# A change to a kernel

A Trainium2 kernel in raw Bass. Each change is traced through the code before it is run; then its result is given, and at the end why.

## The inputs

From the reference program:

~~~python
D_MODEL = 1024
BATCH = 1
SEQ = 512
DEPTH = 2
DEC_BATCH = 8
DEC_SEQ = 1
PAST_LEN = 1024
PAGE_SIZE = 128
N_MIXERS = 2
N_CONV_LAYERS = (DEPTH + 1) // 2
N_ATTN_LAYERS = DEPTH // 2
SC_WIDTH = 3
GROUPS = ((128, 1), (512, 4), (2048, 16))
N_GROUPS = len(GROUPS)
H_SLOT = 8
HEAD_DIM = 64
ATTN_WIDTH = H_SLOT * HEAD_DIM
QKV_WIDTH = N_GROUPS * 3 * ATTN_WIDTH
N_BUCKETS = 32
MAX_DISTANCE = 2048
QB = 128
D_FF = 2816
FFN_CONV_WIDTH = 3
EPS = 1e-6
SCALE = HEAD_DIM ** -0.5
NEG = -1e30
kernel_name = 'hybrid_shortconv_dilated_swa_convffn_step'
_drawn_inputs = setup_inputs
def setup_inputs(seed: int = 0) -> dict:
    key = jax.random.key(seed)
    ks = jax.random.split(key, 24)
    def nrm(k, shape, scale):
        return scale * jax.random.normal(k, shape, jnp.float32)
    buf = [min(win, PAST_LEN) for win, _ in GROUPS]
    return {
        'x_prompt': nrm(ks[0], (BATCH, SEQ, D_MODEL), 1.0),
        'x_sample': nrm(ks[1], (DEC_BATCH, DEC_SEQ, D_MODEL), 1.0),
        'state_sc_conv': nrm(ks[2], (N_CONV_LAYERS, DEC_BATCH, SC_WIDTH - 1, D_MODEL), 1.0),
        'cache_kv_d1': nrm(ks[3], (N_ATTN_LAYERS, DEC_BATCH, buf[0], 2, H_SLOT, HEAD_DIM), 1.0),
        'cache_kv_d4': nrm(ks[4], (N_ATTN_LAYERS, DEC_BATCH, buf[1], 2, H_SLOT, HEAD_DIM), 1.0),
        'cache_kv_d16': nrm(ks[5], (N_ATTN_LAYERS, DEC_BATCH, buf[2], 2, H_SLOT, HEAD_DIM), 1.0),
        'state_ffn_conv': nrm(ks[6], (DEPTH, DEC_BATCH, FFN_CONV_WIDTH - 1, D_FF), 1.0),
        'norm_mix': 1.0 + nrm(ks[7], (DEPTH, D_MODEL), 0.02),
        'norm_ffn': 1.0 + nrm(ks[8], (DEPTH, D_MODEL), 0.02),
        'sc_w_in': nrm(ks[9], (N_CONV_LAYERS, D_MODEL, 3 * D_MODEL), D_MODEL ** -0.5),
        'sc_conv_w': nrm(ks[10], (N_CONV_LAYERS, SC_WIDTH, D_MODEL), SC_WIDTH ** -0.5),
        'sc_w_out': nrm(ks[11], (N_CONV_LAYERS, D_MODEL, D_MODEL), D_MODEL ** -0.5),
        'attn_w_qkv': nrm(ks[12], (N_ATTN_LAYERS, D_MODEL, QKV_WIDTH), D_MODEL ** -0.5),
        'attn_q_norm': 1.0 + nrm(ks[13], (N_ATTN_LAYERS, HEAD_DIM), 0.02),
        'attn_k_norm': 1.0 + nrm(ks[14], (N_ATTN_LAYERS, HEAD_DIM), 0.02),
        'attn_w_out': nrm(ks[15], (N_ATTN_LAYERS, ATTN_WIDTH, D_MODEL), ATTN_WIDTH ** -0.5),
        'rel_bias': nrm(ks[16], (N_BUCKETS, N_GROUPS * H_SLOT), 0.5),
        'ffn_w_gate': nrm(ks[17], (DEPTH, D_MODEL, D_FF), D_MODEL ** -0.5),
        'ffn_w_up': nrm(ks[18], (DEPTH, D_MODEL, D_FF), D_MODEL ** -0.5),
        'ffn_conv_w': nrm(ks[19], (DEPTH, FFN_CONV_WIDTH, D_FF), FFN_CONV_WIDTH ** -0.5),
        'ffn_conv_b': nrm(ks[20], (DEPTH, D_FF), 0.02),
        'ffn_w_down': nrm(ks[21], (DEPTH, D_FF, D_MODEL), D_FF ** -0.5),
    }
def setup_inputs(seed=0):
    import zlib
    import numpy as np
    out = dict(_drawn_inputs(seed))
    spreads = {}
    factors = {'attn_q_norm': 8.0, 'attn_k_norm': 4.128, 'ffn_conv_b': 5.049}
    for name, (base, spread) in spreads.items():
        noise = np.random.default_rng([zlib.crc32(name.encode()), seed]).standard_normal(out[name].shape)
        drawn = base * np.exp(spread * noise) if base else spread * noise
        out[name] = __import__('jax').numpy.asarray(drawn.astype(out[name].dtype))
    for name, factor in factors.items():
        out[name] = (out[name] * factor).astype(out[name].dtype)
    return out
~~~

## The kernel

This version passes the check below. Parts that the changes do not touch are left out, as marked.

~~~python
import math
from contextlib import ExitStack
import numpy as np
import concourse.bass as bass
from concourse import mybir
F32 = mybir.dt.float32
F32R = mybir.dt.float32r
ALU = mybir.AluOpType
ACT = mybir.ActivationFunctionType
AX_X = mybir.AxisListType.X
P = 128
D = 1024
DK = D // P
SEQ = 512
NS = 8
HALF = 260
HP = SEQ // 2
HS = NS // 2
FF = 2816
FK = FF // P
# ... lines 21 to 23 left out
NP_ = AW // P
# ... lines 25 to 35 left out
BIG = 3.0e38
EPS = 1e-6
SCALE = DH ** -0.5
NCLS = 4
# ... lines 40 to 46 left out
PC_MIX, PC_FFN, PC_SCW = 0, 2 * DK, 4 * DK
PC_L = (7 * DK, 7 * DK + 4 * FK)
NPC = 7 * DK + 8 * FK
# ... lines 50 to 55 left out
def bias_onehot():
    t = np.zeros((NB + 1, VW), np.float32)
    for g, off, n, top in ((0, 0, V0, SEQ - 1), (1, V0, 256, P - 1), (2, V0 + 256, 256, P - 1)):
        step = (1, 1, NCLS)[g]
# ... lines 60 to 74 left out
class Stage:
# ... lines 76 to 80 left out
    def chunk(self, it, c):
        return it * self.per_body + (self.chunk0 + c)
# ... lines 83 to 90 left out
class Chain:
    def __init__(self, eng, sem):
        self.eng, self.sem, self.base = eng, sem, 0
        self.it, self.per, self.local = 0, 0, 0
    def begin(self, it=0, per=0):
        self.it, self.per, self.local = it, per, 0
    def after(self, ins):
        ins.then_inc(self.sem, 1)
        self.local += 1
        self.eng.wait_ge(self.sem, self.it * self.per + (self.base + self.local))
# ... lines 101 to 103 left out
def build(nc, x_prompt, x_sample, state_sc, cache1, cache4, cache16, state_ffn, norm_mix, norm_ffn, sc_w_in,
# ... lines 105 to 113 left out
    with ExitStack() as ctx:
        def sb(name, shape, dt=F32):
            return ctx.enter_context(nc.sbuf_tensor(name, shape, dt))
        def sem(name):
            return ctx.enter_context(nc.semaphore(name))
        x = sb("x", [P, DK, 2, HALF])
        with ExitStack() as same:
            hh = same.enter_context(nc.sbuf_tensor("hh", [P, DK, 2, HALF], F32R))
            hl = same.enter_context(nc.sbuf_tensor("hl", [P, DK, 2, HALF], F32R))
        held = sb("held", [P, 2 * DK * 2 * HALF])
        r = sb("r", [P, 2, HALF])
        ssq = sb("ssq", [P, 2, HALF])
# ... lines 126 to 130 left out
        sv = sb("sv", [P, CO])
        sq = sv[:, 0:2 * HALF].rearrange("p (h n) -> p h n", h=2)
        y32 = sb("y32", [P, 2, HALF])
        t1 = sb("t1", [P, 2, HALF])
        params = sb("params", [P, NPC])
# ... lines 136 to 145 left out
        with ExitStack() as same:
            yh_r = same.enter_context(nc.sbuf_tensor("yh", [P, FK, 2, HALF], F32R))[:]
            yl_r = same.enter_context(nc.sbuf_tensor("yl", [P, FK, 2, HALF], F32R))[:]
        big = sb("big", [P, ACTB])
        yh = yh_r.bitcast(F32)
        NYT = NP_
# ... lines 152 to 164 left out
        pt = [attn(4 * P) for _ in range(2)]
# ... lines 166 to 177 left out
        acc = ctx.enter_context(nc.psum_tensor("acc", [P, 2, 2, 512], F32))
        M = ctx.enter_context(nc.psum_tensor("M", [P, 2, 512], F32))
        N = ctx.enter_context(nc.psum_tensor("N", [P, 2, 512], F32))
        chunk_loaded = [sem(f"chunk_loaded{s}") for s in range(4)]
        hi_done = sem("hi_done")
        split_done = sem("split_done")
        chunk_used = sem("chunk_used")
# ... lines 185 to 204 left out
        x_ready = sem("x_ready")
        h_ready = sem("h_ready")
        sq_ready = sem("sq_ready")
        hl_ready = sem("hl_ready")
        ssq_ready = sem("ssq_ready")
        ms_ready = sem("ms_ready")
        r_ready = sem("r_ready")
        u_ready = sem("u_ready")
# ... lines 213 to 237 left out
        pt_ready = sem("pt_ready")
        pt_kept = sem("pt_kept")
# ... lines 240 to 273 left out
        wo_used = sem("wo_used")
# ... lines 275 to 286 left out
        S_IN, S_OUT, S_GU0, S_DN0, S_QKV, S_WO, S_GU1, S_DN1 = stages
# ... lines 288 to 308 left out
        B0, B1 = acc[:, 1, 0], acc[:, 1, 1]
        OUT = slice(2 * P, 3 * P)
        wo_h = yh_r[:, NYT:NYT + 2].rearrange("p f h n -> p (f h n)")[:, 0:DK * P].rearrange("p (m n) -> p m n", m=DK)
        wo_l = yl_r[:, NYT:NYT + 2].rearrange("p f h n -> p (f h n)")[:, 0:DK * P].rearrange("p (m n) -> p m n", m=DK)
# ... lines 313 to 320 left out
        ytok = big[:, 0:4 * D].rearrange("p (s n) -> p s n", s=4)
        xs_c = big[:, 4 * D:4 * D + DK * NS].rearrange("p (k n) -> p k n", k=DK)
        ys_tok = big[0:NS, 5 * D:6 * D]
        OUT_ALL = 16 * (2 + 2 * 5 + 2 * NG + 9)
        PIECE = ((0, 1), (0, 2), (1, 1), (0, 3), (1, 2), (0, 4), (1, 4), (0, 6))
        def x_bank(m):
            return (M[:, 0], M[:, 1], N[:, 0], N[:, 1])[m % 4].rearrange("p (h n) -> p h n", h=2)
        def x_square(m):
# ... lines 329 to 334 stand in the diff
        @block.sync
        def _(sp):
            def load(st, it, c, w, k0, k1, col):
                g = st.chunk(it, c)
                sp.wait_ge(split_done, g + 1)
                sp.dma_start(wraw[:, c % 4, 0:k1 - k0, :], w[:, k0:k1, bass.ds(col, P)]) \
                    .then_inc(chunk_loaded[c % 4], 16)
            w = kmajor(sc_w_in[0])
# ... lines 343 to 544 left out
        def _(pool):
# ... lines 546 to 571 left out
        GAIN = (PC_MIX, PC_FFN, PC_MIX + DK, PC_FFN + DK)
# ... lines 573 to 580 left out
        def prompt(a):
            return a[:, :, 0:HP]
        def sample(a):
            return a[:, :, HP:HALF]
        u_prompt = u[:, 2:2 + SEQ].rearrange("p (h n) -> p h n", h=2)
        u_rows = u[:, 2 + SEQ:CW].rearrange("p (b w) -> p b w", w=3)
        u_new = u_rows[:, :, 2].rearrange("p (h n) -> p h n", h=2)
# ... lines 588 to 597 left out
        def _(act):
            ch = Chain(act, act_chain)
# ... lines 600 to 609 left out
            def step(st, it, c, last=False):
                g = st.chunk(it, c)
                act.wait_ge(chunk_used, g + 1)
                if last and c >= st.per_body - 2:
                    return
                for di, cc in ahead(st, c):
                    split_hi(st, it + di, cc)
            def gained(norm, m, n):
                act.wait_ge(x_ready, n + 1)
                c = GAIN[norm]
                if norm != 3:
                    act.wait_ge(ssq_ready, n + 1)
                nc.scalar.activation(hh[:, bass.ds(m, 1)], x[:, bass.ds(m, 1)], ACT.Copy,
                                     scale=params[:, bass.ds(m + c, 1)]).then_inc(h_ready, 1)
                if norm == 3:
                    act.wait_ge(ssq_ready, n + 1)
                nc.scalar.activation(sq, x[:, bass.ds(m, 1)].rearrange("p o h n -> p (o h) n"),
                                     ACT.Square).then_inc(sq_ready, 1)
# ... lines 628 to 631 left out
            def conv_act(v, f, hist, keep, nk, wcol, bcol):
# ... lines 633 to 638 left out
                if bcol is None:
                    nc.scalar.activation(cv[:], u[:, 0:CO], ACT.Copy,
                                         scale=params[:, bass.ds(f + wcol, 1)]).then_inc(c0_ready, 1)
                else:
                    nc.scalar.activation(cv[:], u[:, 0:CO], ACT.Identity, bias=params[:, bass.ds(f + bcol, 1)],
                                         scale=params[:, bass.ds(f + wcol, 1)]).then_inc(c0_ready, 1)
                k = newh[:, 0:18 * nk].rearrange("p (x f) -> p x f", f=nk)[:, :, bass.ds(f, 1)]
                nc.scalar.activation(k[:, 0:16].rearrange("p (b w) o -> p b (w o)", w=2), u_rows[:, :, 1:3], ACT.Copy)
                nc.scalar.activation(k[:, 16:18].rearrange("p w o -> p (w o)"), u[:, SEQ:SEQ + 2],
                                     ACT.Copy).then_inc(rows_kept, 1)
            def y_hi(n, slot):
                act.wait_ge(y_ready, n + 1)
                nc.scalar.activation(yh_r[:, bass.ds(slot, 1)].rearrange("p o h n -> p (o h) n"), y32[:],
                                     ACT.Copy).then_inc(yh_ready, 1)
            nc.scalar.preload_act_table_set("natural_log_exp_and_others")
            act.wait_ge(params_ready, 1)
            def x_high(m):
                act.wait_ge(xt_ready, m + 1)
                nc.scalar.activation(hh[:, m, :, 0:HP], x_bank(m), ACT.Copy,
                                     scale=params[:, PC_MIX + m:PC_MIX + m + 1]).then_inc(h_ready, 1)
            def x_copy(m):
                act.wait_ge(hl_ready, m + 1)
                nc.scalar.activation(x[:, m, :, 0:HP], x_bank(m), ACT.Copy).then_inc(x_odd, 1)
            x_high(0)
            act.wait_ge(chunk_loaded[0], 16)
            nc.scalar.activation(wh[0][:, 0:DK // 2], wraw[:, 0, 0:DK // 2], ACT.Copy).then_inc(hi_first, 1)
            x_high(1)
            nc.scalar.activation(wh[0][:, DK // 2:DK], wraw[:, 0, DK // 2:DK], ACT.Copy).then_inc(hi_done, 1)
# ... lines 667 to 677 left out
            for m in range(DK):
                if m >= 2:
                    act.wait_ge(ssq_ready, m)
# ... lines 681 to 684 left out
                nc.scalar.activation(x_square(m), x[:, m], ACT.Square).then_inc(sq_ready, 1)
# ... lines 686 to 688 left out
            for v in range(DK):
                it, j = v // 4, v % 4
                for c in range(3):
                    if v or c:
                        step(S_IN, it, 3 * j + c)
                if v == 0:
                    act.wait_ge(params_ready, 2)
                conv_act(v, v, hist_sc, newh, DK, PC_SCW, None)
                y_hi(v, v)
            ch.end()
            def ffn(layer, gu, dn, norm, v0, y0, x0, next_norm):
                nc.scalar.preload_act_table(ACT.Silu)
                pc = PC_L[layer]
                def gates(it, opened):
# ... lines 703 to 714 stand in the diff
                with act.Fori(layer, FK // 2) as it:
                    gates(it, False)
                ch.end(FK // 2)
                rows_out(layer)
                def down(it, last):
                    for c in range(12):
                        step(dn, it, c, last)
                        if c % 3 == 2 and next_norm is not None:
                            m = it * 4 + c // 3
                            gained(next_norm, m, m + x0)
# ... lines 725 to 758 left out
            ch.begin()
            rms(1)
            ch.end()
            act.wait_ge(vec_out, 48)
            ffn(0, S_GU0, S_DN0, 1, DK, DK, 2 * DK, 2)
            ch.begin()
            def exp_unit(n, h2):
                act.wait_ge(neg_ready, 2 * n + h2 + 1)
                nc.scalar.activation(lg[h2], lg[h2], ACT.Exp, bias=small[:, 8 * h2 + 1:8 * h2 + 2], scale=-1.0,
                                     accum_out=small[:, 8 * h2 + 2:8 * h2 + 3]).then_inc(e_ready, 1)
# ... lines 769 to 778 stand in the diff
                    act.wait_ge(norm_ready, q)
                ch.after(nc.scalar.activation(inv, N[:, :, 0:HALF], ACT.Ln, bias=small[:, 7:8]))
                nc.scalar.activation(inv, inv, ACT.Exp, scale=-0.5).then_inc(inv_ready, 1)
            def squares(q):
                act.wait_ge(qk_ready, q + 1)
                nc.scalar.activation(sq, qk_t[:, q % 2, :].rearrange("p (h n) -> p h n", h=2),
                                     ACT.Square).then_inc(qsq_ready, 1)
            def keep_kv(p, g):
# ... lines 787 to 789 left out
                nc.scalar.activation(kv_tok[:, p % 2, g].rearrange("p t k d -> p k t d"),
                                     N[:].rearrange("p k (t d) -> p k t d", t=4), ACT.Copy).then_inc(kv_kept, 1)
            def keep_queries(ps, bank):
# ... lines 793 to 795 left out
                nc.scalar.activation(row_q[:], bank[0:NG * NS, 0:P], ACT.Copy).then_inc(rowq_kept, 1)
            def pair_y(pair):
                act.wait_ge(o_kept, pair * NCLS + NCLS)
                dst = yh_r[:, pair, :, 0:HP]
                nc.scalar.activation(dst, o32[:].rearrange("p h n -> p (h n)")[:, 0:SEQ]
                                     .rearrange("p (h n) -> p h n", h=2), ACT.Copy).then_inc(yh_ready, 1)
            def sample_exp(ps):
                act.wait_ge(samp_m, ps + 1)
                nc.scalar.activation(se, sl, ACT.Exp, bias=small[0:W, 4:5], scale=-1.0,
                                     accum_out=small[0:W, 5:6]).then_inc(samp_e, 1)
            def keep_values(ps):
                act.wait_ge(samp_v, ps + 1)
                nc.scalar.activation(samp_out, B0[:, 0:2 * P], ACT.Copy).then_inc(samp_o, 1)
            def sample_y(ps):
                act.wait_ge(samp_t, ps + 1)
                for h2 in range(2):
                    s = slice(h2 * DH, h2 * DH + DH)
                    last = nc.scalar.activation(yh_r[s, ps, :, HP:HALF], sample_rows(s, h2), ACT.Copy)
                last.then_inc(ys_hi, 1)
# ... lines 815 to 840 left out
            p, n0 = NP_ - 1, (NP_ - 1) * NCLS
# ... lines 842 to 844 left out
            sample_y(p - 1)
            pair_y(p - 1)
            keep_kv(p, 2)
            for j in range(NCLS - 1):
                exp_unit(n0 + j, 0)
                step(S_WO, 0, 2 * j)
                exp_unit(n0 + j, 1)
                scale_unit(n0 + j)
                step(S_WO, 0, 2 * j + 1)
                pt_copies(n0 + j, N)
# ... lines 855 to 873 stand in the diff
            ffn(1, S_GU1, S_DN1, 3, DK + FK, DK + FK, 4 * DK, None)
            for i in (0, 1, 3, 5, None, 7):
                if i is None:
                    act.wait_ge(fin_ts, 1)
                    nc.scalar.activation(ys_tok[:, 0:D // 2], M[0:NS, 0, :], ACT.Copy).then_inc(fin_act, 1)
                else:
                    t, h2 = i % 4, i // 4
                    act.wait_ge(fin_t, i + 1)
                    nc.scalar.activation(ytok[:, t, h2 * D // 2:(h2 + 1) * D // 2], piece_bank(i),
                                         ACT.Copy).then_inc(fin_act, 1)
        @block.vector
        def _(dve):
            V = nc.vector
            ch = Chain(dve, dve_chain)
            def split_lo(st, it, c):
                dve.wait_ge(hi_done, st.chunk(it, c) + 1)
                k = split_tiles(st, it, c)
                V.tensor_tensor(wl[c % 2][:, 0:k], wraw[:, c % 4, 0:k], wh[c % 2][:, 0:k].bitcast(F32),
                                ALU.subtract).then_inc(split_done, 1)
            def splits(st, it, c, last=False):
                if last and c >= st.per_body - 2:
                    return
                for di, cc in ahead(st, c):
                    split_lo(st, it + di, cc)
            def gained(norm, m, n, last=False):
                hm = hh[:, bass.ds(m, 1)].rearrange("p o h n -> p (o h) n").bitcast(F32)
                xm = x[:, bass.ds(m, 1)].rearrange("p o h n -> p (o h) n")
                dve.wait_ge(h_ready, n + 1)
                V.scalar_tensor_tensor(out=hl[:, bass.ds(m, 1)].rearrange("p o h n -> p (o h) n"), in0=xm,
                                       scalar=params[:, bass.ds(m + GAIN[norm], 1)], in1=hm,
                                       op0=ALU.mult, op1=ALU.subtract).then_inc(hl_ready, 1)
                dve.wait_ge(sq_ready, n + 1)
                dve.wait_ge(ssq_ready, n + 1)
                V.tensor_tensor(ssq[:], ssq[:], sq, ALU.add).then_inc(ssq_ready, 1)
# ... lines 908 to 916 stand in the diff
                dve.wait_ge(chunk_used, st.chunk(it, c) + 1)
                V.tensor_tensor(xm, acc[:, par, :, 0:HALF], xm, ALU.add).then_inc(x_ready, 1)
                dve.wait_ge(x_ready, n + 1)
                dve.sem_inc(acc_free, 1)
            def taps(v, f, w1, w2):
                dve.wait_ge(c0_ready, v + 1)
                ch.after(V.scalar_tensor_tensor(out=cv[:], in0=u[:, 1:1 + CO], scalar=params[:, bass.ds(f + w1, 1)],
                                                in1=cv[:], op0=ALU.mult, op1=ALU.add))
                V.scalar_tensor_tensor(out=cv[:], in0=u[:, 2:2 + CO], scalar=params[:, bass.ds(f + w2, 1)],
                                       in1=cv[:], op0=ALU.mult, op1=ALU.add).then_inc(conv_done, 1)
            def y_lo(n, slot):
                dve.wait_ge(yh_ready, n + 1)
                V.tensor_tensor(yl_r[:, bass.ds(slot, 1)].rearrange("p o h n -> p (o h) n"), y32[:],
                                yh[:, bass.ds(slot, 1)].rearrange("p o h n -> p (o h) n"),
                                ALU.subtract).then_inc(yl_ready, 1)
                dve.wait_ge(yl_ready, n + 1)
            V.memset(small[:, 0:1], 0.0).then_inc(split_done, 4)
# ... lines 934 to 936 left out
            V.memset(ssq[:], 0.0).then_inc(ssq_ready, 1)
            V.memset(small[:, 6:7], 0.0).then_inc(acc_free, 2)
            dve.wait_ge(setup_t, 1)
            V.tensor_copy(params[:, 0:2 * DK], acc[:, 1, 0, 0:2 * DK]).then_inc(params_ready, 1)
            dve.wait_ge(setup_t, 2)
            V.tensor_copy(x[:, :, :, HP:HALF],
                          N[:, 1, 64:64 + DK * NS].rearrange("p (m h n) -> p m h n", m=DK, h=2)).then_inc(rows_split, 1)
# ... lines 944 to 946 left out
            V.tensor_tensor(gained_rows.rearrange("p m h n -> p m (h n)"),
                            N[:, 1, 64:64 + DK * NS].rearrange("p (m n) -> p m n", m=DK),
                            params[:, PC_MIX:PC_MIX + DK].rearrange("p (m o) -> p m o", o=1).to_broadcast([P, DK, NS]),
                            ALU.mult).then_inc(rows_split, 1)
            dve.wait_ge(rows_split, 2)
            V.tensor_copy(hh[:, :, :, HP:HALF], gained_rows).then_inc(rows_split, 1)
            dve.wait_ge(rows_split, 3)
            V.tensor_tensor(hl[:, :, :, HP:HALF], gained_rows, hh[:, :, :, HP:HALF].bitcast(F32),
                            ALU.subtract).then_inc(rows_split, 1)
            def x_low(m):
                dve.wait_ge(h_ready, m + 1)
                V.scalar_tensor_tensor(out=hl[:, m, :, 0:HP], in0=x_bank(m),
                                       scalar=params[:, PC_MIX + m:PC_MIX + m + 1],
                                       in1=hh[:, m, :, 0:HP].bitcast(F32), op0=ALU.mult,
                                       op1=ALU.subtract).then_inc(hl_ready, 1)
            def x_copy(m):
                V.tensor_copy(x[:, m, :, 0:HP], x_bank(m)).then_inc(x_even, 1)
            x_low(0)
            dve.wait_ge(hi_first, 1)
            V.tensor_tensor(wl[0][:, 0:DK // 2], wraw[:, 0, 0:DK // 2], wh[0][:, 0:DK // 2].bitcast(F32),
                            ALU.subtract).then_inc(lo_first, 1)
# ... lines 968 to 970 left out
            V.tensor_tensor(wl[0][:, DK // 2:DK], wraw[:, 0, DK // 2:DK], wh[0][:, DK // 2:DK].bitcast(F32),
                            ALU.subtract).then_inc(split_done, 1)
# ... lines 973 to 995 left out
            for v in range(DK):
                it, j = v // 4, v % 4
                for c, dst in enumerate((bb[:], cc_[:], xx)):
# ... lines 999 to 1001 left out
                    V.tensor_tensor(dst, src[:, :, 0:HALF], r[:], ALU.mult).then_inc(acc_free, 1)
# ... lines 1003 to 1014 left out
                V.tensor_tensor(u_new, sample(cc_), sample(xx), ALU.mult).then_inc(u_ready, 1)
                dve.wait_ge(u_ready, v + 1)
# ... lines 1017 to 1020 left out
                dve.sem_inc(y_ready, 1)
# ... lines 1022 to 1028 left out
            V.tensor_scalar(gq[:, 0:1], gq[:, 0:1], SCALE, None, ALU.mult).then_inc(gain_ready, 1)
            def rows_flush(n):
                dve.wait_ge(rows_t, n + 1)
                if n == 0:
                    V.tensor_copy(newh_tok[:, 0:P], N[:, 1, 0:P])
                    V.tensor_copy(newh_tok[0:16, P:2 * P], N[0:16, 1, P:2 * P]).then_inc(rows_tok, 1)
                else:
                    dve.wait_ge(out_done, 16 * (2 if n == 1 else 7 + 2 * NG))
                    nt = 18 * FK // 4
                    V.tensor_copy(newh_tok[0:nt, :], N[0:nt, 1, :]).then_inc(rows_tok, 1)
            for m in range(DK):
# ... lines 1040 to 1043 left out
                if m == 1:
                    rows_flush(0)
                    dve.wait_ge(vec_mm, 1)
                    for j in range(3):
                        last = V.tensor_copy(vec_sb_t[j], M[QB * j:QB * j + H, 0, :])
                    last.then_inc(vec_sb, 1)
            ch.begin()
            rms(1)
            ch.end()
            def ffn(layer, gu, dn, v0, x0, next_norm, rows_n):
                pc = PC_L[layer]
                def gates(it, opened):
                    ch.begin(it, 6)
                    for i in range(2):
# ... lines 1058 to 1078 stand in the diff
                with dve.Fori(layer, FK // 2) as it:
                    gates(it, False)
                ch.end(FK // 2)
                rows_flush(rows_n)
                def down(it, last):
                    for c in range(12):
                        if c % 3 < 2:
                            dve.wait_ge(chunk_used, dn.chunk(it, c) + 1)
                            splits(dn, it, c, last)
# ... lines 1088 to 1103 left out
            def unit_o(n, bank):
                dve.wait_ge(o_ready, n + 1)
                dst = o32[:].rearrange("p h n -> p (h n)")[:, 0:SEQ].rearrange("p (i c) -> p i c", c=NCLS)
                V.tensor_copy(dst[:, :, n % NCLS], bank[:, OUT]).then_inc(o_kept, 1)
            def unit_max(n, h2):
# ... lines 1109 to 1112 left out
                V.tensor_tensor_reduce(out=lg[h2].rearrange("p (x n) -> p x n", x=2),
                                       in0=M[:, h2, :].rearrange("p (x n) -> p x n", x=2), in1=bias,
                                       scale=-1.0, scalar=BIG, op0=ALU.add, op1=ALU.min,
                                       accum_out=small[:, o + 1:o + 2]).then_inc(neg_ready, 1)
            def unit_scale(n):
                dve.wait_ge(e_ready, 2 * n + 1)
                ch.after(V.reciprocal(small[:, 3:4], small[:, 2:3]))
                V.tensor_scalar(lg[0], lg[0], small[:, 3:4], None, ALU.mult).then_inc(p_ready0, 1)
# ... lines 1121 to 1125 left out
            def tile_out(cc):
                p, c = divmod(cc, 9)
                g = c // 3
                dve.wait_ge(chunk_used, S_QKV.chunk(0, cc) + 1)
# ... lines 1130 to 1176 left out
            def pair_y(pair):
                dve.wait_ge(yh_ready, pair + (DK + FK + 1))
                V.tensor_tensor(yl_r[:, pair, :, 0:HP], o32[:].rearrange("p h n -> p (h n)")[:, 0:SEQ]
                                .rearrange("p (h n) -> p h n", h=2), yh[:, pair, :, 0:HP],
                                ALU.subtract).then_inc(yl_ready, 1)
# ... lines 1182 to 1208 left out
            def sample_pts(ps, bank):
                dve.wait_ge(samp_pt, ps + 1)
                t = bank[:, 0:NG * W].rearrange("p (g m) -> p g m", g=NG)
                V.tensor_copy(pts[:, 0:2, 0:W], t[:, 0:2])
                V.tensor_copy(pts[0:SK[2], 2, 0:W], t[0:SK[2], 2]).then_inc(samp_pts, 1)
            def sample_y(ps):
                dve.wait_ge(ys_hi, ps + 1)
                for h2 in range(2):
                    s = slice(h2 * DH, h2 * DH + DH)
                    last = V.tensor_tensor(yl_r[s, ps, :, HP:HALF], sample_rows(s, h2), yh[s, ps, :, HP:HALF],
                                           ALU.subtract)
                last.then_inc(ys_lo, 1)
# ... lines 1221 to 1270 left out
            def part_residual(m):
                xm = x[:, m]
                dve.wait_ge(chunk_used, S_WO.chunk(0, m) + 1)
                V.tensor_tensor(xm, acc[:, 0, :, 0:HALF], xm, ALU.add).then_inc(acc_free, 1)
            p, n0 = NP_ - 1, (NP_ - 1) * NCLS
# ... lines 1276 to 1281 left out
            for j in range(NCLS - 1):
# ... lines 1283 to 1293 left out
                part_residual(2 * j + 1)
                splits(S_WO, 0, 2 * j + 1)
                key_products(p, j)
                key_sums(p, j)
            unit_max(n0 + 3, 0)
            unit_max(n0 + 3, 1)
            unit_scale(n0 + 3)
            unit_inv(n0 + 3)
            part_residual(6)
# ... lines 1303 to 1329 stand in the diff
            for j in range(2):
                last = V.tensor_copy(xs_c[:, :, j * HS:(j + 1) * HS], x[:, :, j, HP:HALF])
            last.then_inc(fin_xs, 1)
            for i in (2, 4, None, 6):
                if i is None:
                    dve.wait_ge(fin_ts, 1)
                    V.tensor_copy(ys_tok[:, D // 2:D], M[0:NS, 1, :]).then_inc(fin_dve, 1)
                else:
# ... lines 1338 to 1341 left out
        def _(pe):
            T = nc.tensor
# ... lines 1344 to 1346 left out
            def products(st, it, c, par, nk, xh, xl, k0, first, last, inserts=None, free_d=2):
                g = st.chunk(it, c)
                pe.wait_ge(split_done, g + 5)
                for k in range(nk):
                    if inserts and k in inserts:
                        inserts[k]()
                    for n, (w, a) in enumerate(((wh, xh), (wh, xl), (wl, xh))):
                        for h2 in range(2):
                            ins = T.matmul(acc[:, par, h2, 0:HALF], w[c % 2][:, k, :], a[:, k0 + k, h2, :],
                                           start=(first and k == 0 and n == 0),
                                           stop=(last and k == nk - 1 and n == 2))
                ins.then_inc(chunk_used, 1)
            def free_acc(st, it, t, d=2):
                pe.wait_ge(acc_free, st.tile(it, t) + (3 - d))
            def mean_square(norm):
                pe.wait_ge(ssq_ready, (norm + 1) * DK + 1)
                for h2 in range(2):
                    ins = T.matmul(N[:, h2, 0:HALF], rms_ones[:], ssq[:, h2, :], start=True, stop=True)
                ins.then_inc(ms_ready, 1)
            def first_chunk(norm):
                def at(k):
                    pe.wait_ge(hl_ready, norm * DK + k + 1)
                    if k == DK - 1:
                        mean_square(norm)
                return {k: (lambda k=k: at(k)) for k in range(DK)}
            def k_step(dst, c, k, xh, xl, first, last):
                for n, (w, a) in enumerate(((wh, xh), (wh, xl), (wl, xh))):
                    for h2 in range(2):
                        ins = T.matmul(dst[:, h2, 0:HALF], w[c % 2][:, k, :], a[:, k, h2, :],
                                       start=(first and n == 0), stop=(last and n == 2))
                return ins
# ... lines 1378 to 1435 left out
            for k in range(DK):
                if k == 4:
                    mean_square(0)
                if k == 6:
                    pe.wait_ge(ms_ready, 2)
# ... lines 1441 to 1451 left out
            ins.then_inc(chunk_used, 1)
# ... lines 1453 to 1465 left out
            for c in range(2):
                free_acc(S_OUT, 0, c)
                pe.wait_ge(split_done, S_OUT.chunk(0, c) + 5)
# ... lines 1469 to 1471 left out
            for c in range(2):
                k_step(acc[:, c], c, DK - 1, yh_r, yl_r, False, True).then_inc(chunk_used, 1)
# ... lines 1474 to 1476 left out
            transpose(N[0:16, 1, P:2 * P], newh[:, P:P + 16]).then_inc(rows_t, 1)
            pe.wait_ge(rb_in, 32)
            pe.wait_ge(gain_ready, 1)
            for g, j, lo, w in ((0, 0, 0, 512), (0, 1, 512, 512), (1, 2, V0, 256), (2, 2, V0 + 256, 256)):
                ins = T.matmul(M[QB * j:QB * j + H, 0, lo % 512:lo % 512 + w], rb[:, g * H:(g + 1) * H],
                               hotb[:, lo:lo + w], start=True, stop=True)
            ins.then_inc(vec_mm, 1)
            for c in range(2, 4):
                free_acc(S_OUT, 0, c)
                products(S_OUT, 0, c, c % 2, DK, yh_r, yl_r, 0, True, True)
            for c in range(4):
                free_acc(S_OUT, 1, c)
                products(S_OUT, 1, c, c % 2, DK, yh_r, yl_r, 0, True, True)
# ... lines 1490 to 1499 stand in the diff
                pe.wait_ge(rows_kept, DK + (layer + 1) * FK + 1)
                nt = 18 * FK // 4
                for j in range(4):
                    ins = transpose(N[0:nt, 1, j * P:(j + 1) * P], newh[:, j * nt:(j + 1) * nt])
                ins.then_inc(rows_t, 1)
                with pe.Fori(0, 2) as it:
                    for c in range(12):
                        k0, k1 = DN_CUT[c % 3]
# ... lines 1508 to 1514 left out
                        products(dn, it, c, (c // 3) % 2, k1 - k0, yh_r, yl_r, k0, c % 3 == 0, c % 3 == 2, waits)
                pe.wait_ge(rows_tok, layer + 2)
            ffn(0, S_GU0, S_DN0, DK, 1)
            def unit_logits(n):
                k, cls = qka[:, (n // NCLS) % 2], n % NCLS
                heads = (slice(0, DH), slice(DH, P))
                if n <= (NP_ - 1) * NCLS:
                    if n:
                        pe.wait_ge(pt_kept, 2 * n)
# ... lines 1524 to 1536 left out
            def unit_transpose(n, bank):
                for h2 in range(2):
# ... lines 1539 to 1541 left out
                    ins.then_inc(pt_ready, 1)
            def unit_values(n):
                cls = n % NCLS
                v = kv_tok[:, (n // NCLS) % 2, :, :, 1]
                if n:
                    pe.wait_ge(o_kept, n)
                pe.wait_ge(pt_kept, 2 * n + 2)
                heads = (slice(0, DH), slice(DH, P))
                for i in (1, 2):
                    for h2, s in enumerate(heads):
                        T.matmul(B1[s, OUT], v[:, i, cls, s], pt[h2][:, (i + 1) * P:(i + 2) * P],
                                 start=(i == 1), stop=False)
                for t in range(4):
                    for h2, s in enumerate(heads):
                        if t == 0:
                            lo, hi, e = 0, 2 * QB, pt[h2][:, P:P + 2 * QB]
                        elif t < 3:
                            lo, hi = QB * t, QB * (t + 2)
                            e = pt[h2][:, lo:lo + 2 * (P + QB)].rearrange("p (x n) -> p x n", x=2)[:, :, 0:QB]
                        else:
                            lo, hi, e = QB * t, P, pt[h2][:, QB * t:P]
                        ins = T.matmul(B1[s, OUT][:, lo:hi], v[:, 0, t, s], e, start=False, stop=(t == 3))
                ins.then_inc(o_ready, 1)
# ... lines 1565 to 1594 left out
            def sample_probs(ps, bank):
                pe.wait_ge(samp_p, ps + 1)
                for g in range(NG):
                    n = SK[g]
                    ins = transpose(bank[0:n, g * W:(g + 1) * W], se[:, SCOL[g]:SCOL[g] + n])
                ins.then_inc(samp_pt, 1)
            def sample_values(ps):
                pe.wait_ge(samp_pts, ps + 1)
                if ps < NP_ - 1:
                    pe.wait_ge(skv_in[1], 80 * ps + 80)
                    pe.wait_ge(skv_in[2], 32 * ps + 32)
                    pe.wait_ge(skv_in[0], 80 * ps + 80)
                else:
                    pe.wait_ge(last_v_in, 16 * 4)
                for i in range(2):
                    for g in range(NG):
                        for t in range(4):
                            ins = T.matmul(B0[QB * t:QB * t + QB, i * P:i * P + P], pts[0:SK[g], g, :],
                                           sval(ps, g)[0:SK[g], 4 * i + t, :], start=(g == 0), stop=(g == NG - 1))
                ins.then_inc(samp_v, 1)
# ... lines 1615 to 1671 left out
            def part_products(m, inserts=None):
                free_acc(S_WO, 0, m, 1)
                products(S_WO, 0, m, 0, NP_ - 1, yh_r, yl_r, 0, True, True, inserts)
            p, n0 = NP_ - 1, (NP_ - 1) * NCLS
# ... lines 1676 to 1691 left out
            for j in range(NCLS - 1):
                unit_transpose(n0 + j, N)
                unit_logits(n0 + j + 1)
                part_products(2 * j + 2)
                if j == 2:
                    pe.wait_ge(row_kept, NP_)
                    sample_logits(p, B0)
                unit_values(n0 + j)
# ... lines 1700 to 1738 stand in the diff
            for i in range(8):
                if i == 4:
                    pe.wait_ge(x_ready, 5 * DK)
                if i == 6:
                    pe.wait_ge(fin_act, 2)
                    pe.wait_ge(fin_xs, 1)
                    for k in range(DK):
                        ins = transpose(M[0:NS, k // 4, (k % 4) * P:(k % 4 + 1) * P], xs_c[:, k, :])
# ... lines 1747 to 1775 left out
~~~

## The check

Each version is built for the chip and then run in the instruction-level simulator with its race detector on. The run must end, and the outputs must be finite and agree with the reference within bounds. A version can fail by a data race, a semaphore race, a deadlock, NaN or inf, wrong values, a read of memory that it has not written, or a refusal by the build. The simulator fills memory that was never written with NaN and refuses most reads of bytes that still belong to an earlier tile.

## Change 1, to the kernel above

~~~diff
--- before.py
+++ after.py
@@ -329,6 +329,9 @@
             return (t1[:], sq)[m % 2] if m else ssq[:]
         def sample_rows(s, h2):
             return B0[s, 2 * P + h2:4 * P:QB + 2].rearrange("p (h n) -> p h n", h=2)
+        def wo_bank(m):
+            return (M, N, acc[:, 1], M, N, M, N, M)[m]
+        WO_FREED = (None, None, None, 0, 1, 3, 4, 5)
         def piece_bank(i):
             return (M[:, 0], M[:, 1], N[:, 0], N[:, 1], acc[:, 0, 0], acc[:, 0, 1], acc[:, 1, 0], acc[:, 1, 1])[i]
         block = ctx.enter_context(nc.Block())
@@ -703,12 +706,15 @@
                     ch.begin(it, 2)
                     for i in range(2):
                         f = it * 2 + i
-                        if i or not opened:
+                        if not opened:
                             step(gu, it, 2 * i)
                         conv_act(f + v0, f, hist_ffn[:, layer], newh, FK, pc, pc + 3 * FK)
                         act.wait_ge(conv_done, f + (v0 + 2))
                         nc.scalar.activation(sv[:], cv[:], ACT.Silu).then_inc(silu_ready, 1)
-                        step(gu, it, 2 * i + 1)
+                        if not opened or i:
+                            step(gu, it, 2 * i + 1)
+                        else:
+                            step(gu, it, 2)
                         y_hi(f + y0, f)
                 if layer:
                     gates(0, True)
@@ -769,10 +775,12 @@
             def scale_unit(n):
                 act.wait_ge(inv_sum, n + 1)
                 nc.scalar.activation(lg[1], lg[1], ACT.Copy, scale=small[:, 11:12]).then_inc(p_ready1, 1)
+            def pt_copy(n, bank, h2):
+                act.wait_ge(pt_ready, 2 * n + h2 + 1)
+                nc.scalar.activation(pt[h2], bank[:, h2, :], ACT.Copy).then_inc(pt_kept, 1)
             def pt_copies(n, bank):
                 for h2 in range(2):
-                    act.wait_ge(pt_ready, 2 * n + h2 + 1)
-                    nc.scalar.activation(pt[h2], bank[:, h2, :], ACT.Copy).then_inc(pt_kept, 1)
+                    pt_copy(n, bank, h2)
             def head_rms(q):
                 act.wait_ge(qms_ready, q + 1)
                 if q:
@@ -855,19 +863,36 @@
             exp_unit(n0 + 3, 0)
             exp_unit(n0 + 3, 1)
             scale_unit(n0 + 3)
+            pt_copy(n0 + 3, N, 0)
+            sample_exp(p)
+            pt_copy(n0 + 3, N, 1)
             step(S_WO, 0, 6)
-            sample_exp(p)
-            pt_copies(n0 + 3, N)
             act.wait_ge(wo3_in, 16)
             nc.scalar.activation(wo_h, wo_raw, ACT.Copy).then_inc(wo3_hi, 1)
+            pair_y(p)
             keep_values(p)
+            sample_y(p)
             step(S_WO, 0, 7)
-            pair_y(p)
-            sample_y(p)
             ch.end()
-            for m in range(DK):
-                gained(3, m, m + 3 * DK)
+            def last_high(m):
+                act.wait_ge(x_ready, m + (3 * DK + 1))
+                nc.scalar.activation(hh[:, m], x[:, m], ACT.Copy,
+                                     scale=params[:, GAIN[3] + m:GAIN[3] + m + 1]).then_inc(h_ready, 1)
+            def last_square(m):
+                if m >= 3:
+                    act.wait_ge(ssq_ready, 3 * DK + m)
+                nc.scalar.activation(x_square(m), x[:, m], ACT.Square).then_inc(sq_ready, 1)
+            last_high(0)
+            for m in range(1, 4):
+                last_high(m)
+                last_square(m - 1)
+            for m in range(4, DK):
+                last_high(m)
+            last_square(3)
             step(S_GU1, 0, 0)
+            for m in range(4, DK):
+                last_square(m)
+            step(S_GU1, 0, 1)
             ch.begin()
             rms(3)
             ch.end()
@@ -908,9 +933,8 @@
             def rms(norm):
                 dve.wait_ge(ms_ready, 2 * norm + 1)
                 V.tensor_scalar(r[:], N[:, :, 0:HALF], EPS, None, ALU.add).then_inc(ms_ready, 1)
-                if norm == 3:
-                    splits(S_GU1, 0, 0)
-                ch.after(V.memset(ssq[:], 0.0))
+                if norm < 2:
+                    ch.after(V.memset(ssq[:], 0.0))
                 dve.wait_ge(r_ready, norm + 1)
             def residual(st, it, c, par, m, n):
                 xm = x[:, bass.ds(m, 1)].rearrange("p o h n -> p (o h) n")
@@ -1058,21 +1082,25 @@
                         f = it * 2 + i
                         dve.wait_ge(chunk_used, gu.chunk(it, 2 * i) + 1)
                         dve.wait_ge(rows_kept, f + (v0 + 1))
-                        V.tensor_tensor(u_prompt, acc[:, 0, :, 0:HP], prompt(r), ALU.mult)
-                        V.tensor_tensor(u_new, acc[:, 0, :, HP:HALF], sample(r), ALU.mult).then_inc(u_ready, 1)
+                        gate, up = (M, N) if opened and i else (acc[:, 0], acc[:, 1])
+                        V.tensor_tensor(u_prompt, gate[:, :, 0:HP], prompt(r), ALU.mult)
+                        V.tensor_tensor(u_new, gate[:, :, HP:HALF], sample(r), ALU.mult).then_inc(u_ready, 1)
                         dve.wait_ge(u_ready, f + (v0 + 1))
                         dve.sem_inc(acc_free, 1)
-                        if i or not opened:
+                        if not opened:
                             splits(gu, it, 2 * i)
                         taps(f + v0, f, pc + FK, pc + 2 * FK)
+                        if opened and i == 0:
+                            splits(gu, it, 2)
                         dve.wait_ge(silu_ready, f + (layer * FK + 1))
                         V.tensor_tensor(prompt(t1), conv_prompt(sv), prompt(r), ALU.mult)
                         ch.after(V.tensor_tensor(sample(t1), conv_rows(sv), sample(r), ALU.mult))
                         dve.wait_ge(chunk_used, gu.chunk(it, 2 * i + 1) + 1)
-                        ch.after(V.tensor_tensor(y32[:], acc[:, 1, :, 0:HALF], t1[:], ALU.mult))
+                        ch.after(V.tensor_tensor(y32[:], up[:, :, 0:HALF], t1[:], ALU.mult))
                         dve.sem_inc(acc_free, 1)
                         dve.sem_inc(y_ready, 1)
-                        splits(gu, it, 2 * i + 1)
+                        if i or not opened:
+                            splits(gu, it, 2 * i + 1)
                         y_lo(f + v0 + YOFF[layer], f)
                 if layer:
                     gates(0, True)
@@ -1303,27 +1331,45 @@
             sample_max(p, B0)
             unit_o(n0 + 2, B1)
             sample_norm(p)
+            sample_pts(p, B0)
             splits(S_WO, 0, 6)
-            sample_pts(p, B0)
-            part_residual(7)
+            unit_o(n0 + 3, B1)
             dve.wait_ge(wo3_hi, 1)
             dve.wait_ge(kv_out, 16 * 9 * p)
             V.tensor_tensor(wo_l, wo_raw, wo_h.bitcast(F32), ALU.subtract).then_inc(wo3_lo, 1)
-            unit_o(n0 + 3, B1)
             pair_y(p)
-            splits(S_WO, 0, 7)
+            part_residual(7)
             sample_y(p)
             def last_residual(m):
                 if m == 0:
                     dve.wait_ge(acc_free, S_WO.tile(0, DK) + 2)
                 dve.wait_ge(wo_used, m + 1)
-                V.tensor_tensor(x[:, m], (M, N)[m % 2][:, :, 0:HALF], x[:, m], ALU.add).then_inc(x_ready, 1)
+                V.tensor_tensor(x[:, m], wo_bank(m)[:, :, 0:HALF], x[:, m], ALU.add).then_inc(x_ready, 1)
+            def last_low(m):
+                dve.wait_ge(x_ready, m + (3 * DK + 1))
+                dve.wait_ge(h_ready, m + (3 * DK + 1))
+                V.scalar_tensor_tensor(out=hl[:, m], in0=x[:, m], scalar=params[:, GAIN[3] + m:GAIN[3] + m + 1],
+                                       in1=hh[:, m].bitcast(F32), op0=ALU.mult,
+                                       op1=ALU.subtract).then_inc(hl_ready, 1)
+            def last_sum(m):
+                dve.wait_ge(sq_ready, m + (3 * DK + 1))
+                dve.wait_ge(ssq_ready, m + (3 * DK + 1))
+                if m:
+                    V.tensor_tensor(ssq[:], ssq[:], x_square(m), ALU.add).then_inc(ssq_ready, 1)
+                else:
+                    dve.sem_inc(ssq_ready, 1)
             last_residual(0)
             for m in range(DK):
                 if m + 1 < DK:
                     last_residual(m + 1)
-                dve.wait_ge(x_ready, m + (3 * DK + 1))
-                gained(3, m, m + 3 * DK)
+                last_low(m)
+                if m == 1:
+                    splits(S_WO, 0, 7)
+            for m in range(DK):
+                last_sum(m)
+                if m == 3:
+                    splits(S_GU1, 0, 0)
+            splits(S_GU1, 0, 1)
             rms(3)
             ch.end()
             ffn(1, S_GU1, S_DN1, DK + FK, 4 * DK, None, 2)
@@ -1490,10 +1536,15 @@
             pe.wait_ge(rows_tok, 1)
             pe.wait_ge(vec_sb, 1)
             def ffn(layer, gu, dn, y0, norm):
-                for c in range(4) if norm is not None else (2, 3):
-                    free_acc(gu, 0, c)
-                    products(gu, 0, c, c % 2, DK, hh, hl, 0, True, True, first_chunk(norm) if c == 0 else None)
-                with pe.Fori(1, FK // 2) as it:
+                if norm is not None:
+                    for c in range(4):
+                        free_acc(gu, 0, c)
+                        products(gu, 0, c, c % 2, DK, hh, hl, 0, True, True, first_chunk(norm) if c == 0 else None)
+                else:
+                    for c in range(4):
+                        free_acc(gu, 1, c, 4 if c < 2 else 2)
+                        products(gu, 1, c, c % 2, DK, hh, hl, 0, True, True)
+                with pe.Fori(1 if norm is not None else 2, FK // 2) as it:
                     for c in range(4):
                         free_acc(gu, it, c)
                         products(gu, it, c, c % 2, DK, hh, hl, 0, True, True)
@@ -1700,39 +1751,62 @@
                 if j < 2:
                     part_products(2 * j + 3)
             unit_transpose(n0 + 3, N)
-            part_products(7, {1: lambda: sample_probs(p, B0), 2: lambda: sample_values(p)})
-            unit_values(n0 + 3)
+            def last_insert():
+                sample_probs(p, B0)
+                unit_values(n0 + 3)
+                sample_values(p)
+            part_products(7, {2: last_insert})
             sample_transpose(p)
-            for _ in range(4):
+            for _ in range(3):
                 T.matmul(N[:, 0, 0:P], ident[:], ident[:], start=True, stop=True)
+            def last_output(m):
+                if m >= 3:
+                    pe.wait_ge(x_ready, WO_FREED[m] + (3 * DK + 1))
+                for i, (w, a) in enumerate(((wo_h, yh_r), (wo_h, yl_r), (wo_l, yh_r))):
+                    for h2 in range(2):
+                        ins = T.matmul(wo_bank(m)[:, h2, 0:HALF], w[:, m, :], a[:, NP_ - 1, h2, :],
+                                       start=(i == 0), stop=(i == 2))
+                ins.then_inc(wo_used, 1)
+            def gate_step(k):
+                pe.wait_ge(hl_ready, k + (3 * DK + 1))
+                if k == 0:
+                    free_acc(S_GU1, 0, 0, 1)
+                    pe.wait_ge(split_done, S_GU1.chunk(0, 0) + 5)
+                ins = k_step(acc[:, 0], 0, k, hh, hl, k == 0, k == DK - 1)
+                if k == DK - 1:
+                    ins.then_inc(chunk_used, 1)
+            def up_step(k):
+                if k == 0:
+                    pe.wait_ge(x_ready, 2 + (3 * DK + 1))
+                    pe.wait_ge(split_done, S_GU1.chunk(0, 1) + 5)
+                ins = k_step(acc[:, 1], 1, k, hh, hl, k == 0, k == DK - 1)
+                if k == DK - 1:
+                    ins.then_inc(chunk_used, 1)
             pe.wait_ge(yl_ready, DK + FK + NP_)
             pe.wait_ge(ys_lo, NP_)
             pe.wait_ge(wo3_lo, 1)
-            free_acc(S_GU1, 0, 0, 1)
-            pe.wait_ge(split_done, S_GU1.chunk(0, 0) + 5)
-            for m in range(DK):
-                if m >= 2:
-                    pe.wait_ge(x_ready, m + (3 * DK - 1))
-                for i, (w, a) in enumerate(((wo_h, yh_r), (wo_h, yl_r), (wo_l, yh_r))):
-                    for h2 in range(2):
-                        ins = T.matmul((M, N)[m % 2][:, h2, 0:HALF], w[:, m, :], a[:, NP_ - 1, h2, :],
-                                       start=(i == 0), stop=(i == 2))
-                ins.then_inc(wo_used, 1)
-                if m >= 2:
-                    pe.wait_ge(hl_ready, m + (3 * DK - 1))
-                    k_step(acc[:, 0], 0, m - 2, hh, hl, m == 2, False)
-                if m == 5:
-                    free_acc(S_GU1, 0, 1)
-                    pe.wait_ge(split_done, S_GU1.chunk(0, 1) + 5)
-                if m >= 5:
-                    k_step(acc[:, 1], 1, m - 5, hh, hl, m == 5, False)
-            pe.wait_ge(hl_ready, 4 * DK - 1)
-            k_step(acc[:, 0], 0, DK - 2, hh, hl, False, False)
-            pe.wait_ge(hl_ready, 4 * DK)
-            k_step(acc[:, 0], 0, DK - 1, hh, hl, False, True).then_inc(chunk_used, 1)
-            mean_square(3)
-            for k in range(3, DK):
-                ins = k_step(acc[:, 1], 1, k, hh, hl, False, k == DK - 1)
+            for m in range(5):
+                last_output(m)
+            for k in range(3):
+                gate_step(k)
+                last_output(5 + k)
+            gate_step(3)
+            for k in range(4, DK):
+                up_step(k - 4)
+                gate_step(k)
+            for k in range(4, DK):
+                up_step(k)
+            pe.wait_ge(x_ready, 4 * DK)
+            pe.wait_ge(split_done, S_GU1.chunk(0, 2) + 5)
+            for k in range(DK):
+                if k == 3:
+                    mean_square(3)
+                ins = k_step(M, 0, k, hh, hl, k == 0, k == DK - 1)
+            ins.then_inc(chunk_used, 1)
+            pe.wait_ge(ms_ready, 2 * 3 + 2)
+            pe.wait_ge(split_done, S_GU1.chunk(0, 3) + 5)
+            for k in range(DK):
+                ins = k_step(N, 1, k, hh, hl, k == 0, k == DK - 1)
             ins.then_inc(chunk_used, 1)
             ffn(1, S_GU1, S_DN1, DK + FK + NP_, None)
             pe.wait_ge(x_ready, 4 * DK + 4)
~~~

### Trace

1. The diff, hunk by hunk:
- helpers: `wo_bank`, `WO_FREED` over M, N, `acc[:,1]`.
- ACT gates: the opened body drops steps 0 and 1 and moves step 2 into i=0.
- ACT: `pt_copy` is split out.
- ACT tail: `sample_exp` and `pair_y` move; `last_high`, `last_square`, and `step(S_GU1,0,1)` are added.
- DVE `rms`: memset only for norm < 2, and the split is removed.
- DVE gates: opened i=1 reads M and N.
- DVE tail: reordering, then `last_low`, `last_sum` and splits.
- PE `ffn`: body 1 is unrolled with d=4; `Fori` starts at 2.
- PE tail: new order, with chunks 2 and 3 of GU1 going into M and N.

2. Output banks. `last_output` runs m=0..7 in M, N, acc1, M, N, M, N, M. m=3 waits `x_ready` 25 (residual 0, M); m=4 waits 26 (residual 1, N); m=5 waits 28 (residual 3, M); m=6 waits 29 (residual 4, N); m=7 waits 30 (residual 5, M). Each is the last reader of that bank. For m=2, is `acc[:,1]` still being read? B1 is read by `unit_o(n0+3)`, ahead of DVE's `pair_y`, and B0 by both `sample_y` calls. The waits on `yl_ready` and `ys_lo` cover these. `up_step(0)` reuses acc1 after `x_ready` 27, the read by residual 2. Ordered.

3. Can the output, gate and residual chain stall? PE issues outputs 0..4, needing residuals 0 and 1. DVE does residuals 0, 1, low 0, residual 2, low 1, then `splits(S_WO,0,7)`. That split needs ACT's `step(S_WO,0,7)`, issued before `last_high(0)` and waiting on chunk 7 of S_WO, already finished. Then gate 0 needs low 0, out5 needs residual 3, gate 1 low 1, out6 residual 4, gate 2 low 2, out7 residual 5. Residual 5 needs out5, residual 6 out6, residual 7 out7. No cycle. Gate 0 also waits `free_acc(S_GU1,0,0,1)`, supplied by `part_residual(7)`.

4. Squares and `ssq`. `ssq_ready` stands at 25 before this norm. Sum j leaves 26+j. `last_square(3)` waits 27, so sum 1 has read `sq`; square 4 waits 28, so sum 2 has read t1; square 7 waits 31, sum 5. Square 0 writes `ssq` itself, and `last_sum(0)` only increments after `sq_ready` 25. Sum 7 gives 33, which `mean_square(3)` awaits as 4*8+1. Does dropping the memset for norm 2 leave stale sums? Norm 3 overwrites `ssq` with square 0, while norms 1 and 2 still receive the memsets of `rms(0)` and `rms(1)`. The last reader of `ssq` before that overwrite is the norm-2 matmul, whose `ms_ready` DVE awaits in `rms(2)` and whose `r` feeds everything afterwards. Whether t1 also serves as attention scratch is in omitted lines.

5. ACT against DVE there. ACT: highs 0..7 with squares 0..2 between, square 3, step GU1 0, squares 4..7, step GU1 1. DVE: lows 0..7, sums 0..3, split GU1 0, sums 4..7, split GU1 1, `rms(3)`. Square 3 needs sum 1, which needs only squares 0 and 1 and the lows. Step 0 needs chunk 0, finished by gate 7, which needs low 7 and up steps 0..3; those need GU1 chunk 1's split, done at m==1. Step 1 needs up 7, with no further sum. PE's `mean_square` at k==3 needs sum 7 and nothing behind it. All advance.

6. M and N as third and fourth accumulators. PE waits `x_ready` 32 before M, so residual 7 (M) and residual 6 (N) have been read. `mean_square(3)` overwrites N while M's group is open in other banks. DVE's `rms` reads N and raises `ms_ready` to 8; PE waits 8 before its k steps in N. Weight slots: `k_step(M,0,...)` takes wh[0], holding chunk 2, with `split_done` awaited; N takes wh[1], chunk 3. hh and hl are complete after gate 7.

7. `acc_free`. It begins at 2, and `free_acc` waits tile+3-d. With GU1 tiles 0..3 in acc0, acc1, M, N, tile 4 (d=4) requires tile 0 freed; tile 5 requires tile 1; tile 6 (d=2) requires tile 4; tile 7 requires tile 5. The loop from it=2 begins with tile 8 needing tile 6. DVE frees in the order 0, 1, 2, 3 in `gates(0, True)`, matching `gate, up`. The last trip, it=11, follows the same rule. M and N were read long before `N[0:nt,1]` is rewritten, since that waits on all `rows_kept`.

8. Split order in the opened gates. Chunk 2 and 3 splits are already done by steps 0 and 1. ACT i=0: Silu, then step 2, producing chunk 4. DVE i=0: taps, then `splits(gu,0,2)`. Does DVE wait on ACT while ACT waits on DVE? Silu needs `conv_done`, issued by the preceding taps; step 2 needs PE chunk 2. Neither needs later DVE work. i=1: both do step 3 after Silu and y, giving chunk 5. Chunks are split in the order 2, 3, 4, 5, with none doubled. `ch.begin(it, 6)` still sees three `after` calls per i.

9. Attention tail. The insert at k==2 exists, since nk is NP_-1 = 3. It waits `samp_p`, then `o_kept` and `pt_kept` 2n+2, then `samp_pts`. DVE order is `sample_max`, `unit_o(n0+2)`, `sample_norm`, `sample_pts`, and only then `splits(S_WO,0,6)`. ACT does pt 0, `sample_exp`, pt 1, step 6. `sample_norm` presumably needs `sample_exp`, which needs `sample_max`, issued earlier; pt 0 needs `unit_transpose(n0+3)`, issued before the products. No loop appears.

10. After it: DVE `unit_o(n0+3)` precedes its wait on `wo3_hi`, and ACT writes wo_h before `pair_y`, which waits `o_kept`. DVE's `pair_y` waits `yh_ready`; `part_residual(7)` waits the finished products. ACT `keep_values`, PE `sample_transpose`, ACT `sample_y`, DVE `sample_y` follow. The filler matmuls write N only after `unit_values` waited for both pt copies, so ACT has left N.

11. Bank sharing. The Trainium skill's PSUM page makes two engines on one bank × quadrant at once an error. `unit_values` in B1 runs beside `sample_pts` reading B0, different banks. `sample_values` rewrites B0 only after `samp_pts`. `unit_o(n0+3)` reads B1 while PE works in B0 and acc0.

12. Forecast: a pass. The riskiest new access is the up product in N after the mean square, closed by `pe.wait_ge(ms_ready, 2 * 3 + 2)`; next is tile 4 in acc0, closed by d=4. What remains open is omitted aliasing of t1 and the hidden look-ahead helper.

Verdict before the run: it passes the check (chance of passing: 84 in 100).

### Result

The version passed the check. It also gave the right result on a Trainium2 chip.

## Why change 1 passed

A near version failed with a data race:

~~~text
RaceCondition: Single-core race (core 0)
READ(sv) without proper synchronization with prior op WRITE(sv) which is Activation instruction #589, but this READ is only synchronized with Activation instructions through #588.
Prior Instruction I-1997 : ACT Activation wait:S[ssq_ready]>=26 out=[dt.float32@sv_set:[[536, 128], [1, 520]]] in=[dt.float32@x_set+1560:[[4160, 128], [1, 520]], 0, 1, 0] func=ActivationFunctionType.Square  update:S[sq_ready]++1
Current Instruction I-3837 : DVE TensorTensor wait:S[ssq_ready]>=26 out=[dt.float32@ssq_set:[[520, 128], [1, 520]]] in=[dt.float32@ssq_set:[[520, 128], [1, 520]], dt.float32@sv_set:[[536, 128], [1, 520]]] op=AluOpType.add  update:S[ssq_ready]++1
~~~

From that version to this one:

~~~diff
--- before.py
+++ after.py
@@ -881,5 +881,5 @@
             def last_square(m):
                 if m >= 3:
-                    act.wait_ge(ssq_ready, 3 * DK + m - 1)
+                    act.wait_ge(ssq_ready, 3 * DK + m)
                 nc.scalar.activation(x_square(m), x[:, m], ACT.Square).then_inc(sq_ready, 1)
             last_high(0)
~~~

The tightest new spot is buffer reuse among the squares. `x_square` returns `(t1[:], sq)[m % 2] if m else ssq[:]`, so squares 1 and 3 both fill `sq`, the start of `sv`. ACT must not write square 3 until DVE's `last_sum(1)` has read square 1.

`ssq_ready` stands at 25 when this norm starts. Sum 0 raises it to 26 and sum 1 to 27. The line `act.wait_ge(ssq_ready, 3 * DK + m)` gives 27 for m=3, so sum 1 has finished; at m=4 it gives 28, which covers sum 2's read of `t1`, and so on up to m=7.

The near version waited `3 * DK + m - 1`, which is 26 for m=3, reached after sum 0 alone. Its message names that pair. I-1997 is the ACT Square reading x at offset 1560, that is 3 × 520, so m=3, waiting for 26. I-3837 is the DVE add reading `sv` and itself waiting for `ssq_ready` 26, which is sum 1. Both could start at the same count.

The deciding rule comes from the message: the read must be ordered with the write of the same bytes. The architecture page of the Trainium skill agrees that engines synchronize only through semaphores. The near version on a chip: not run.

The trace in hindsight. Step 4 decided it: "`last_square(3)` waits 27, so sum 1 has read `sq`" is exactly the order whose loss raced in the near version, and its counts 25, 26+j and 33 recompute.

False: step 1, "the opened body drops steps 0 and 1": the old opened body already skipped step 0, so only step 1 goes. Step 7, "The last trip, it=11": FK // 2 is 11 and the loop ends at it=10. Step 8, "both do step 3 after Silu and y": ACT issues `step` before `y_hi`.

Steps 3, 5 and 8 relied on the unprinted look-ahead helper, and step 9 guessed `sample_norm`'s needs. The pass settles the doubts about `t1` aliasing and look-ahead for this run.

To carry over. When squares or other temporaries rotate through a few buffers across two engines, compute for each reuse the semaphore count that the previous user's reader leaves, and check that the writer waits for that count and not one less.
